# A change to a kernel

A Trainium2 kernel in raw Bass. Each change is traced through the code before it is run; then its result is given, and at the end why.

## The inputs

From the reference program:

~~~python
D_MODEL = 1024
BATCH = 1
SEQ = 128
DEPTH = 1
DEC_BATCH = 1
DEC_SEQ = 1024
PAST_LEN = 256
GRID_W = 64
CONV_W = D_MODEL // 2
DN_HEADS = 4
DK = 128
DV = 128
QK_W = DN_HEADS * DK
V_W = DN_HEADS * DV
D_MIX = CONV_W + V_W
D_FF = ((8 * D_MODEL // 3 + 127) // 128) * 128
CHUNK = 64
EPS = 1e-6
IN_COLS = 3 * CONV_W + 2 * QK_W + 2 * V_W + 4 * DN_HEADS
kernel_name = "hybrid_conv_gdn_diffusion_step"
_drawn_inputs = setup_inputs
def setup_inputs(seed: int = 0) -> dict:
    key = jax.random.key(seed)
    ks = jax.random.split(key, 24)
    nrm = lambda k, shape, s: jax.random.normal(k, shape, jnp.float32) * s
    dt = jnp.exp(jax.random.uniform(ks[10], (DEPTH, 2, DN_HEADS), jnp.float32,
                                    np.log(1e-3), np.log(1e-1)))
    return {
        "x_prompt": nrm(ks[0], (BATCH, SEQ, D_MODEL), 1.0),
        "x_sample": nrm(ks[1], (DEC_BATCH, DEC_SEQ, D_MODEL), 1.0),
        "state_deltanet": nrm(ks[2], (DEC_BATCH, DEPTH, 2, DN_HEADS, DK, DV), 0.3),
        "c": nrm(ks[3], (DEC_BATCH, D_MODEL), 1.0),
        "c_ctx": nrm(ks[4], (D_MODEL,), 1.0),
        "w_ada": nrm(ks[5], (DEPTH, D_MODEL, 6 * D_MODEL), 0.5 * D_MODEL ** -0.5),
        "b_ada": nrm(ks[6], (DEPTH, 6 * D_MODEL), 0.02),
        "norm1_w": 1.0 + nrm(ks[7], (DEPTH, D_MODEL), 0.02),
        "w_in": nrm(ks[8], (DEPTH, D_MODEL, IN_COLS), D_MODEL ** -0.5),
        "conv_a_w": nrm(ks[9], (DEPTH, 3, CONV_W), 0.5),
        "qkv_conv_w": nrm(ks[11], (DEPTH, 3, 2 * QK_W + V_W), 0.5),
        "a_log": jnp.log(jax.random.uniform(ks[12], (DEPTH, 2, DN_HEADS), jnp.float32, 1.0, 16.0)),
        "dt_bias": dt + jnp.log(-jnp.expm1(-dt)),
        "o_norm_w": 1.0 + nrm(ks[13], (DEPTH, DV), 0.02),
        "w_out": nrm(ks[14], (DEPTH, D_MIX, D_MODEL), D_MIX ** -0.5),
        "norm2_w": 1.0 + nrm(ks[15], (DEPTH, D_MODEL), 0.02),
        "w_up": nrm(ks[16], (DEPTH, D_MODEL, 2 * D_FF), D_MODEL ** -0.5),
        "ffn_conv_w": nrm(ks[17], (DEPTH, 3, 3, D_FF), 1.0 / 3.0),
        "w_down": nrm(ks[18], (DEPTH, D_FF, D_MODEL), D_FF ** -0.5),
        "final_norm_w": 1.0 + nrm(ks[19], (D_MODEL,), 0.02),
    }
def setup_inputs(seed=0):
    import zlib
    import numpy as np
    out = dict(_drawn_inputs(seed))
    spreads = {}
    factors = {'state_deltanet': 2.838, 'o_norm_w': 22.394, 'norm2_w': 8.0, 'final_norm_w': 8.153}
    for name, (base, spread) in spreads.items():
        noise = np.random.default_rng([zlib.crc32(name.encode()), seed]).standard_normal(out[name].shape)
        drawn = base * np.exp(spread * noise) if base else spread * noise
        out[name] = __import__('jax').numpy.asarray(drawn.astype(out[name].dtype))
    for name, factor in factors.items():
        out[name] = (out[name] * factor).astype(out[name].dtype)
    return out
~~~

## The kernel

This version passes the check below. Parts that the changes do not touch are left out, as marked.

~~~python
import numpy as np
import concourse.bass as bass
from concourse import mybir
from concourse.alu_op_type import AluOpType as ALU
F32 = mybir.dt.float32
F32R = mybir.dt.float32r
I32 = mybir.dt.int32
ACT = mybir.ActivationFunctionType
P = 128
D = 1024
KT = D // P
LAT, CTX = 1024, 128
# ... lines 13 to 18 stand in the diff
TT_ = T // P
CH = 64
DFF = 2816
FB = DFF // P
EPS = 1e-6
C_BADA, C_N1, C_N2, C_NF, C_CA, C_QK, C_ON, C_C, C_CC, C_FFN = 0, 48, 56, 64, 72, 84, 120, 121, 129, 137
# ... lines 25 to 32 left out
N_CONST = C_D32 + P
Q = 32
BIG = 1e30
N_ADA = 48
N_QKV, N_AB, N_CONV, N_GATE = 12, 1, 12, 4
N_Z = N_QKV + N_AB + N_CONV + N_GATE
N_OUT = 8
GROUPS = 5
# ... lines 41 to 44 left out
U_OUT = N_Z
U_FFN = U_OUT + N_OUT
U_TAIL = U_FFN + 1 + 12 * GROUPS
N_SPLIT = U_TAIL + 5
B_FFN = U_FFN
B_TAIL = B_FFN + 1 + 16 * GROUPS
ORDER = [4, 5, 6, 7, 12, 8, 9, 10, 11, 0, 1, 2, 3]
# ... lines 52 to 70 left out
class Tally:
    def __init__(self, sem):
        self.sem, self.n, self.i, self.per, self.n0 = sem, 0, None, 0, 0
    def inc(self, ins):
        ins.then_inc(self.sem, 1)
        self.n += 1
        return self.n
    def value(self, n=None):
        n = self.n if n is None else n
        return n if self.i is None else self.i * self.per + n
# ... lines 81 to 86 left out
def build(nc, const, preds, xT, s0, wts, y_out, s_out, yc_d, g_d):
    BLK = T * 4
    at = [16512]
    def place(name, shape, dt, off=None):
        n = 4
        for s in shape[1:]:
            n *= s
        if off is None:
            off = at[0]
            at[0] += (n + 31) // 32 * 32
        return nc.alloc_sbuf_tensor_at(name, shape, dt, offset=off)
    cst = place("cst", [P, N_CONST], F32)
    mod = place("mod", [P, 48, 2], F32)
    sc1 = place("sc1", [P, KT, 2], F32)
    sc2 = place("sc2", [P, KT, 2], F32)
# ... lines 102 to 104 left out
    biases = place("biases", [P, 4], F32)
# ... lines 106 to 109 left out
    def blk(n):
        return R0 + n * BLK
    assert blk(35) < 229344
    hH = place("hH", [P, KT, T], F32R, blk(0))
    hL = place("hL", [P, KT, T], F32R, blk(8))
    X = place("X", [P, KT, T], F32, blk(16))
# ... lines 116 to 150 left out
    SC = tail_place("SC", [P, TT_, 2, 20])
# ... lines 152 to 210 left out
    pH = place("pH", [P, 4, T], F32R, blk(24))
    pL = place("pL", [P, 4, T], F32R, blk(28))
    GS = (ROWS + 2) * (GRID + 2)
    G = place("G", [P, GS + ZC], F32, blk(32))
# ... lines 215 to 225 stand in the diff
    def mat(name):
        k = C_MAT + MATS.index(name) * P
        return cst[:, k:k + P]
    def bank3(side, n):
        return ps[:, 3 * side + n, 0:TW]
    q_d = nc.dram_tensor("q_d", (P, H, T), F32, kind="Internal").ap()
    tok_d = nc.dram_tensor("tok_d", (P, TT_, 2 * H, P), F32, kind="Internal").ap()
# ... lines 233 to 240 stand in the diff
             "pH_ready pL_ready pL_last y_ready dve_step act_step").split()
    loaded = "kv_in q_in gb_in lz_in og_in og_late".split()
    steps = ("r_mask q_decayed o_sq o_scaled gb_exp r_exp ke vnew tt_off tt_low o_ln o_rs o_add "
             "y_val tt_diag tx_diag z_copy state pt vb o_red o_sum o_final ks qs ty ds out trq q_sq q_sum qk fin zz tt21").split()
# ... lines 245 to 251 stand in the diff
        if n > 1:
            with eng.Fori(0, n) as i:
                for u in range(4):
                    body(i * 4 + (lo + u), lo + u, i)
        else:
            n = 0
        for w in range(lo + 4 * n, hi):
# ... lines 259 to 261 left out
    NG, BG, BT, KE, CD = range(0, 20, 4)
# ... lines 263 to 273 left out
    def heads(k):
        return ps[:, k, :].rearrange("p (h n) -> p h n", h=H)
    def lane_of(t, d):
        m = (t % 4) * 2 * H + d * H
        return slice(m, m + H)
    def field_of(t, d, f):
        return SC[:, t, d, f:f + H]
    def along(ap, n):
        return ap.unsqueeze(2).broadcast_to([ap.shape[0], ap.shape[1], n])
# ... lines 283 to 288 stand in the diff
        return x + 1 if x < LAST - 1 else x
    def bank_of(d):
        return range(4 * d, 4 * d + 4)
    def gate_tile(d, i):
# ... lines 293 to 299 left out
    with nc.Block() as block:
        @block.sync
        def _(sp):
            sp.dma_start(cst[:, 0:C_MAT], const[:, 0:C_MAT]).then_inc(s["cst_in"], 16)
            def load(w, w4, i):
                u = w - N_ADA if isinstance(w, int) else len(ORDER)
                src = N_ADA + ORDER[u] if u < len(ORDER) else w
                sp.dma_start(raw[:, w4 % RAW, :], wts[src]).then_inc(raw_in[w4 % RAW], 16)
            def ada_load(a):
                if a >= ARAW:
                    sp.wait_ge(s["ada_used"], a - ARAW + 1)
# ... lines 311 to 432 left out
                             yc_d[:, 4 * k + 2:4 * k + 4, :].bitcast(F32)).then_inc(s["ycB_in"], 16)
            for q in range(4):
                x_again(q)
            for d in range(2):
# ... lines 437 to 447 stand in the diff
            gp = nc.gpsimd
            def square(d, t, i):
                b = dl[d]
                seen(pool, "o_sum", d, i)
                done(gp.tensor_tensor(b["osq"][:], oTok[:, t], oTok[:, t], ALU.mult), "o_sq")
            def scale(d, t, i):
                b = dl[d]
                seen(pool, "o_rs", d, i + 1)
                done(gp.tensor_tensor(oTok[:, t], oTok[:, t], along(b["rs"][:], P), ALU.mult), "o_scaled")
# ... lines 457 to 481 left out
        def delta_act(act):
# ... lines 483 to 495 left out
            def key_end(d, y):
# ... lines 497 to 500 left out
                for h in range(H):
                    last = A(b["ke"][y % 2][:, h, :], b["kv"][:, h, :], ACT.Copy,
                             scale=SC[:, t, d, KE + h:KE + h + 1])
# ... lines 504 to 507 left out
            for x in range(-1, TT_):
# ... lines 509 to 523 left out
                if y < TT_:
# ... lines 525 to 527 left out
                    for d in range(2):
# ... lines 529 to 531 left out
                        for c in range(2):
                            r = slice(CH * c + Q * d, CH * c + Q * d + Q)
                            f = slice(CH * c + Q - Q * d, CH * c + 2 * Q - Q * d)
                            A(b["TT"][y % 2][r, :, f], ps[r, 1, o:o + P].rearrange("p (h n) -> p h n", h=H), ACT.Copy,
                              scale=-1.0)
# ... lines 537 to 558 left out
                if y < TT_:
                    for d in range(2):
                        own, other = rows_of(d), rows_of(1 - d)
                        seen(act, "tt21", d, y + 1)
                        src = ps[own, bank_of(d)[1], 2 * P:4 * P].rearrange("p (h n) -> p h n", h=H)
# ... lines 564 to 566 left out
        def delta_dve(dve):
# ... lines 568 to 580 left out
                    done(V.tensor_scalar(b["S"][:], heads(bank_of(d)[0]), 1.0, None, ALU.mult), "state")
                    return
                for h in range(H):
                    last = V.scalar_tensor_tensor(b["S"][:, h, :], b["S"][:, h, :], SC[:, t, d, CD + h:CD + h + 1],
                                                  heads(bank_of(d)[0])[:, h, :], ALU.mult, ALU.add)
# ... lines 586 to 605 left out
            def middle(y):
                dve.wait_ge(s["M1_ps"], y + 1)
                for c in range(2):
                    r = slice(CH * c, CH * c + Q)
                    src = ps[r, 1, 0:2 * P].rearrange("p (d h n) -> p d h n", d=2, h=H)
# ... lines 611 to 637 left out
            for x in range(-1, TT_):
# ... lines 639 to 671 left out
                if pre:
                    for d in range(2):
                        seen(dve, "zz", d, y + 1)
                        src = ps[0:CH, bank_of(d)[1], 0:2 * P].rearrange("p (h n) -> p h n", h=H)
# ... lines 676 to 687 left out
        def delta_pe(pe):
            M = nc.tensor.matmul
# ... lines 690 to 707 left out
            def solve(d, x):
                b = dl[d]
                src = b["Y"] if x < LAST else b["vb"]
# ... lines 711 to 896 left out
        def _(act):
# ... lines 898 to 900 left out
            act.wait_ge(s["sc_zero"], 1)
            for k, col in enumerate((C_C, C_CC)):
                last = A(scT[:, :, k], cst[:, col:col + KT], ACT.Tanh, scale=0.5)
            last.then_inc(s["act_step"], 1)
            def ada_rows(m):
                act.wait_ge(s["ada_used"], 8 * m + 8)
                if m >= 2:
                    act.wait_ge(s["modps_ready"], m - 1)
                A(modrow[:, m % 2, :], ps[:, ada_bank(m), :], ACT.Copy).then_inc(s["modrow_ready"], 1)
            astep = Tally(s["act_step"])
            astep.n = 1
            def square(k, b, sqb, total):
                if k == 0:
                    act.wait_ge(s[f"x_in{b // 2}"], 16)
                else:
                    xb = (U_OUT, B_TAIL + 3)[k - 1] + b
                    act.wait_ge(side_free[xb % 2], xb // 2 + 1)
                if b >= 3:
                    act.wait_ge(s["sq_used"], 6 * k + b - 2)
                if b < KT - 1:
                    A(sqb[:, b % 2, :] if b else total[:], X[:, b, :], ACT.Square).then_inc(s["sq_ready"], 1)
                else:
                    for n in range(NT):
                        c = slice(n * TW, n * TW + TW)
                        A(sqb[:, b % 2, c], X[:, b, c], ACT.Square).then_inc(s["sq_last"], 1)
            def norm_rstd(k, rs, side):
                for n in range(NT):
                    act.wait_ge(s["st_done"], NT * k + n + 1)
                    last = A(rs[:, n * TW:n * TW + TW], bank3(side, n), ACT.Ln, scale=1.0 / D, bias=biases[:, 0:1])
# ... lines 930 to 935 stand in the diff
                    act.wait_ge(s["u_ready"], 8 * k + b + 1)
                    A(hH[:, b, 0:LAT], ubuf[:, b % 2, 0:LAT], ACT.Identity, bias=mod[:, shift * 8 + b, 0:1])
                    A(hH[:, b, LAT:T], ubuf[:, b % 2, LAT:T], ACT.Identity,
                      bias=mod[:, shift * 8 + b, 1:2]).then_inc(s["hH_ready"], 1)
            for b in range(4):
                square(0, b, sq, ss)
            ada_rows(0)
            for b in range(4, KT):
# ... lines 944 to 946 left out
            def high(u, u4, i):
                act.wait_ge(raw_in[u4 % RAW], landed(u4, i))
                A(wH[:, u4 % 2, :], raw[:, u4 % RAW, :], ACT.Copy).then_inc(s["wh_ready"], 1)
# ... lines 950 to 962 left out
            def token_major(n):
                if n == 0:
                    act.wait_ge(s["abt_ready"], 1)
                    act.wait_ge(s["modps_ready"], 6)
                act.wait_ge(s["tok_ps"], n + 1)
# ... lines 968 to 1048 left out
            for j in range(4):
                for k in range(3):
# ... lines 1051 to 1053 left out
                    if k == 0:
# ... lines 1055 to 1058 left out
                        last.then_inc(side_free[b % 2], 1)
# ... lines 1060 to 1062 left out
                    if k == 2:
                        act.wait_ge(side_free[b % 2], b // 2 + 1)
# ... lines 1065 to 1068 left out
            for g in range(N_GATE):
                b = U_GATE + g
                act.wait_ge(s["blk_done"], b + 1)
# ... lines 1072 to 1075 left out
                if g:
                    act.wait_ge(side_free[(b - 1) % 2], (b - 1) // 2 + 1)
# ... lines 1078 to 1080 left out
            act.wait_ge(side_free[(N_Z - 1) % 2], (N_Z - 1) // 2 + 1)
# ... lines 1082 to 1084 left out
            seen(act, "o_final", 0, 5)
            seen(act, "o_final", 1, 4)
            for h in range(H):
                A(oH[:, h, :].rearrange("p (t n) -> p t n", n=P), oTok[:, :, h, :], ACT.Copy).then_inc(s["mixH"], 1)
# ... lines 1089 to 1097 stand in the diff
            def gt_block(f, side):
                if not isinstance(f, int) or f:
                    act.wait_ge(s["fc_done"], f)
                evac_rows(side, gs, gc, 1).then_inc(side_free[side], 1)
# ... lines 1102 to 1104 left out
            def p_high(f, f4, slot, side, nfree):
                act.wait_ge(side_free[side], nfree)
                A(pH[:, slot, :], fa[:, f4 % 2, :], ACT.Copy).then_inc(s["pH_ready"], 1)
            act.wait_ge(s["blk_done"], B_FFN + 1)
            high(U_FFN + 2, U_FFN + 2, 0)
            gt_block(0, B_FFN % 2)
            with act.Fori(0, GROUPS) as g:
                ub0, b0 = U_FFN + 1, B_FFN + 1
                for f in range(4):
                    act.wait_ge(s["blk_done"], g * 16 + (b0 + 2 * f + 1))
# ... lines 1115 to 1117 left out
                    act.wait_ge(s["blk_done"], g * 16 + (b0 + 2 * f + 2))
                    high(g * 12 + (ub0 + 2 * f + 3), ub0 + 2 * f + 3, g * 3)
                    p_high(g * 4 + f, f, f, (b0 + 2 * f + 1) % 2, g * 8 + ((b0 + 2 * f + 1) // 2 + 1))
                for j in range(4):
                    act.wait_ge(s["blk_done"], g * 16 + (b0 + 8 + 2 * j + 2))
                    high(g * 12 + (ub0 + 8 + j + 2), ub0 + 8 + j + 2, g * 3)
            f0 = 4 * GROUPS
            act.wait_ge(s["blk_done"], B_TAIL + 1)
            high(U_TAIL + 2, U_TAIL + 2, 0)
            gelu(f0, f0)
            gt_block(f0 + 1, B_TAIL % 2)
            act.wait_ge(s["blk_done"], B_TAIL + 2)
            high(U_TAIL + 3, U_TAIL + 3, 0)
            p_high(f0, f0, 0, (B_TAIL + 1) % 2, (B_TAIL + 1) // 2 + 1)
            gelu(f0 + 1, f0 + 1)
            act.wait_ge(s["blk_done"], B_TAIL + 3)
# ... lines 1134 to 1144 stand in the diff
            V.memset(biases[:, 0:1], EPS)
            V.memset(biases[:, 1:2], P * EPS * EPS)
            V.memset(biases[:, 2:3], 1.0).then_inc(s["bias_set"], 1)
            V.memset(scT[:], 0.0).then_inc(s["sc_zero"], 1)
            dve.wait_ge(s["cst_in"], 16)
            V.tensor_scalar(wqk[:], cst[:, C_QK:C_QK + 36], 0.5, None, ALU.mult)
            V.tensor_scalar(onw[:], cst[:, C_ON:C_ON + 1], 0.5, None, ALU.mult).then_inc(s["oz"], 1)
            dve.wait_ge(s["act_step"], 1)
# ... lines 1153 to 1155 left out
            last.then_inc(s["sc_ready"], 1)
            dve.wait_ge(s["sc_ready"], 1)
            V.tensor_scalar(scT[:, :, 0:2], scT[:, :, 0:2], 0.5, None, ALU.mult).then_inc(s["sc_ready"], 1)
            def add_bias(lo, hi, n):
                dve.wait_ge(s["modps_ready"], hi)
                V.tensor_tensor(mod[:, 8 * lo:8 * hi, :],
                                ps[:, 7, 16 * lo:16 * hi].rearrange("p (b k) -> p b k", k=2),
                                cst[:, C_BADA + 8 * lo:C_BADA + 8 * hi].unsqueeze(2).broadcast_to([P, 8 * (hi - lo), 2]),
                                ALU.add).then_inc(s["mod_ready"], 1)
                dve.wait_ge(s["mod_ready"], n)
            def scale_of(dst, row, col):
                V.scalar_tensor_tensor(dst[:], mod[:, 8 * row:8 * row + 8, :], 1.0,
                                       cst[:, col:col + 8].unsqueeze(2).broadcast_to([P, 8, 2]),
                                       ALU.add, ALU.mult).then_inc(s["mod_ready"], 1)
            def norm_apply(k, scl, ubuf, rs, shift):
                dve.wait_ge(s["rstd_ready"], k + 1)
                def u_of(b):
                    if b >= 2:
                        dve.wait_ge(s["hL_ready"], 8 * k + b - 1)
                    for which, (lo, hi) in enumerate(((0, LAT), (LAT, T))):
                        last = V.scalar_tensor_tensor(ubuf[:, b % 2, lo:hi], X[:, b, lo:hi], scl[:, b, which:which + 1],
                                                      rs[:, lo:hi], ALU.mult, ALU.mult)
                    last.then_inc(s["u_ready"], 1)
                u_of(0)
                for b in range(KT):
                    if b + 1 < KT:
                        u_of(b + 1)
                    dve.wait_ge(s["hH_ready"], 8 * k + b + 1)
                    dve.wait_ge(s["u_ready"], 8 * k + b + 1)
                    for which, (lo, hi) in enumerate(((0, LAT), (LAT, T))):
                        last = V.scalar_tensor_tensor(hL[:, b, lo:hi], ubuf[:, b % 2, lo:hi],
                                                      mod[:, shift * 8 + b, which:which + 1],
                                                      hH[:, b, lo:hi].bitcast(F32), ALU.add, ALU.subtract)
                    last.then_inc(s["hL_ready"], 1)
            def add_square(k, b, sqb, total):
                dve.wait_ge(s["sq_ready"], 7 * k + b + 1)
                if b > 1:
                    dve.wait_ge(s["sq_used"], 6 * k + b - 1)
                V.tensor_tensor(total[:], total[:], sqb[:, b % 2, :], ALU.add).then_inc(s["sq_used"], 1)
# ... lines 1195 to 1226 left out
                V.tensor_reduce(ssk[:, n, :], sqst[n % 2][:], mybir.AxisListType.X, ALU.add).then_inc(s["ssk_done"], 1)
# ... lines 1228 to 1350 left out
            for j in range(4):
# ... lines 1352 to 1377 left out
                dve.wait_ge(s["blk_done"], b + 1)
# ... lines 1379 to 1382 left out
                last.then_inc(side_free[b % 2], 1)
# ... lines 1384 to 1386 left out
            for g in range(N_GATE):
# ... lines 1388 to 1391 left out
                else:
                    dve.wait_ge(side_free[(b - 1) % 2], (b - 1) // 2 + 1)
# ... lines 1394 to 1396 left out
                last.then_inc(side_free[b % 2], 1)
                solve_lanes(b)
            delta_dve(dve)
            for h in range(H):
                dve.wait_ge(s["mixH"], h + 1)
                V.tensor_tensor(oL[:, h, :].rearrange("p (t n) -> p t n", n=P), oTok[:, :, h, :],
                                oH[:, h, :].bitcast(F32).rearrange("p (t n) -> p t n", n=P),
                                ALU.subtract).then_inc(s["mixL"], 1)
            def residual(b, side, ob, gate):
                xs = (lambda lo, hi: X[:, ob, lo:hi])
                for n in range(NT):
                    lo, hi = n * TW, min((n + 1) * TW, LAT)
                    last = V.scalar_tensor_tensor(xs(lo, hi), bank3(side, n)[:, 0:hi - lo], mod[:, gate * 8 + ob, 0:1],
                                                  xs(lo, hi), ALU.mult, ALU.add)
# ... lines 1411 to 1426 stand in the diff
            fch = Tally(s["dve_step"])
            def conv9(f, f4, side, nfree, beside=None):
                dve.wait_ge(side_free[side], nfree)
                dst = fa[:, f4 % 2, 0:LAT].rearrange("p (r c) -> p r c", c=GRID)
                dctx = fa[:, f4 % 2, LAT:T]
                w = (lambda t: cst[:, C_FFN + FB * t + f:C_FFN + FB * t + f + 1]) if isinstance(f, int) else \
                    (lambda t: cst[:, bass.ds(f + (C_FFN + FB * t), 1)])
                first = True
                for dy in range(3):
                    for dx in range(3):
                        src = gs[:, dy:dy + ROWS, dx:dx + GRID]
# ... lines 1438 to 1448 left out
                        else:
# ... lines 1450 to 1452 left out
                            dve.wait_ge(s["dve_step"], fch.value())
            def product(f, f4, side, ndone):
                dve.wait_ge(s["gelu_done"], f + 1)
                dve.wait_ge(s["blk_done"], ndone)
# ... lines 1457 to 1459 left out
                last.then_inc(side_free[side], 1)
            def p_low(f4, slot, nhigh):
                dve.wait_ge(s["pH_ready"], nhigh)
                V.tensor_tensor(pL[:, slot, :], fa[:, f4 % 2, :], pH[:, slot, :].bitcast(F32),
                                ALU.subtract).then_inc(s["pL_last"], 1)
            conv9(0, 0, B_FFN % 2, B_FFN // 2 + 1)
            def group(g, dyn):
                b0 = B_FFN + 1
                for f in range(4):
                    fi = g * 4 + f
                    bg = b0 + 2 * f
                    if f:
                        dve.wait_ge(s["pL_ready"], g * 3 + f)
                    elif dyn:
                        dve.wait_ge(s["pL_last"], g)
# ... lines 1475 to 1478 left out
                for ob in range(KT):
                    b = b0 + 8 + ob
                    dve.wait_ge(s["blk_done"], g * 16 + (b + 1))
                    residual(b, b % 2, ob, 5)
            group(0, False)
            with dve.Fori(1, GROUPS) as g:
                fch.enter(g - 1, 32)
                group(g, True)
                fch.leave(GROUPS - 1)
            f0 = 4 * GROUPS
            dve.wait_ge(s["pL_last"], GROUPS)
            conv9(f0 + 1, f0 + 1, B_TAIL % 2, B_TAIL // 2 + 1,
                  {5: lambda: product(f0, f0, (B_TAIL + 1) % 2, B_TAIL + 2)})
            product(f0 + 1, f0 + 1, (B_TAIL + 2) % 2, B_TAIL + 3)
            p_low(f0 + 1, 1, f0 + 2)
# ... lines 1494 to 1509 stand in the diff
            def ada_unit(a):
                m, kt = a // KT, a % KT
                if m >= 2 and kt == 0:
                    pe.wait_ge(s["modrow_ready"], m)
                pe.wait_ge(ada_in[a % ARAW], (a // ARAW + 1) * 16)
                for j in range(2):
                    o = Q * (2 * (kt % 2) + j)
                    last = M(ps[o:o + Q, ada_bank(m), :], scT[:, kt, :], araw[:, a % ARAW, 512 * j:512 * j + 512],
                             start=(kt < 2), stop=(kt >= KT - 2))
                last.then_inc(s["ada_used"], 1)
            def turn(m):
                pe.wait_ge(s["modrow_ready"], m + 1)
# ... lines 1522 to 1525 left out
                last.then_inc(s["modps_ready"], 1)
            def stats(k, total, last_sq, side):
                pe.wait_ge(s["sq_used"], 6 * k + 6)
                for n in range(NT):
                    M(bank3(side, n), mat("ones"), total[:, n * TW:n * TW + TW], start=True, stop=False)
                for n in range(NT):
                    pe.wait_ge(s["sq_last"], NT * k + n + 1)
                    M(bank3(side, n), mat("ones"), last_sq[:, n * TW:n * TW + TW], start=False,
                      stop=True).then_inc(s["st_done"], 1)
            pe.wait_ge(s["sc_ready"], 2)
            for a in range(14):
                ada_unit(a)
            turn(0)
            pe.wait_ge(s["mat_in"], 16)
            stats(0, ss, sq[:, 1, :], 0)
            for a in range(14, 2 * KT):
# ... lines 1542 to 1557 stand in the diff
                    ready(k)
                    last = product_step(side, k, kts, left, right)
                last.then_inc(s["blk_done"], 1)
            def h_of(k):
                return hH[:, k, :], hL[:, k, :]
            def w_of(u4):
                return lambda w, k: w[:, u4 % 2, k * P:k * P + P]
            def model_block(u, u4, free, ready, of=None):
                pe.wait_ge(s["wl_ready"], u + 1)
                if free[1] is not None:
                    pe.wait_ge(side_free[free[0]], free[1])
                product_block(free[0], KT, w_of(u4), of or h_of, ready)
            def model_pair(u, b, ready, of=None):
                for k in range(KT):
                    ready(k)
                    for o in range(2):
                        if k == 0:
                            pe.wait_ge(s["wl_ready"], u + o + 1)
                            if b + o >= 2:
                                pe.wait_ge(side_free[(b + o) % 2], (b + o) // 2)
                        last = product_step((b + o) % 2, k, KT, w_of(u + o), of or h_of)
                        if k == KT - 1:
                            last.then_inc(s["blk_done"], 1)
            no_wait = lambda k: None
# ... lines 1582 to 1584 left out
            def first_pair(k):
                pe.wait_ge(s["hL_ready"], k + 1)
                if k in (5, 7):
                    ada_group((k - 5) // 2)
            def ada_in_window(b, k):
                if b % 2 == 0 and b <= 8 and k == 5:
                    pe.wait_ge(s["mod_ready"], 1 + b // 2)
# ... lines 1592 to 1655 left out
            for b in (N_Z - 2, N_Z - 1):
                pe.wait_ge(side_free[b % 2], b // 2 + 1)
            delta_pe(pe)
            def mix_of(k):
# ... lines 1660 to 1663 left out
            def mix_ready(k):
# ... lines 1665 to 1679 left out
                if k == 3:
                    seen(pe, "o_scaled", 0, 5)
                    seen(pe, "o_final", 0, 4)
                    for h in range(H):
                        last = nc.tensor.transpose(ps[:, bank_of(1)[2], h * P:h * P + P], oTok[:, LAST, h, :], mat("ident"))
                    done(last, "fin")
# ... lines 1686 to 1697 stand in the diff
                left = lambda o: lambda w, k: w[:, u4 % 2, (k * width + o) * P:(k * width + o) * P + P]
                pe.wait_ge(s["wl_ready"], u + 1)
                if first:
                    pe.wait_ge(s["pL_ready"], nlow)
                    for o in range(2):
                        pe.wait_ge(side_free[(b + o) % 2], bdyn + (b + o) // 2)
                        for k in range(fis - 1):
                            product_step((b + o) % 2, k, fis, left(o), p_of)
                    pe.wait_ge(s["pL_last"], nlast)
                    for o in range(2):
                        product_step((b + o) % 2, fis - 1, fis, left(o), p_of).then_inc(s["blk_done"], 1)
                for o in range(2 if first else 0, width):
                    pe.wait_ge(side_free[(b + o) % 2], bdyn + (b + o) // 2)
                    product_block((b + o) % 2, fis, left(o), p_of, no_wait)
            with pe.Fori(0, GROUPS) as g:
                for k in range(1, 8):
                    u, b = U_FFN + 1 + k, B_FFN + 1 + k
                    model_block(g * 12 + u, u, (b % 2, g * 8 + b // 2), no_wait)
                for j in range(4):
                    u, b = U_FFN + 9 + j, B_FFN + 9 + 2 * j
                    down(g * 12 + u, u, b, g * 8, 4, 2, g * 3 + 3, g + 1, j == 0)
                u, b = U_FFN + 13, B_FFN + 17
# ... lines 1720 to 1729 stand in the diff
    from concourse.bass_utils import run_bass_kernel_spmd
    f = lambda a: np.asarray(a, dtype=np.float32)
    cols = lambda a: f(a).reshape(-1, P).T
    mats, preds, ind = constants()
    rep = lambda a: np.broadcast_to(f(a).reshape(1, -1), (P, 2 * H))
    const = np.ascontiguousarray(np.concatenate([
        cols(b_ada), cols(norm1_w), cols(norm2_w), cols(final_norm_w), cols(conv_a_w), cols(qkv_conv_w),
# ... lines 1737 to 1747 left out
    blk = lambda lo: unit(wi[:, lo:lo + P])
# ... lines 1749 to 1782 left out
~~~

## The check

Each version is built for the chip and then run in the instruction-level simulator with its race detector on. The run must end, and the outputs must be finite and agree with the reference within bounds. A version can fail by a data race, a semaphore race, a deadlock, NaN or inf, wrong values, a read of memory that it has not written, or a refusal by the build. The simulator fills memory that was never written with NaN and refuses most reads of bytes that still belong to an earlier tile.

## Change 1, to the kernel above

~~~diff
--- before.py
+++ after.py
@@ -13,6 +13,7 @@
 T = LAT + CTX
 TW = 384
 NT = T // TW
+LO = 2 * TW
 GRID = 64
 ROWS = LAT // GRID
 H = 4
@@ -215,11 +216,12 @@
     fa = place("fa", [P, 2, T], F32, blk(32) + ((GS + ZC) * 4 + 31) // 32 * 32)
     sq2 = place("sq2", [P, 2, T], F32, blk(28))
     rstd2 = place("rstd2", [P, T], F32, blk(31))
-    ub2 = place("ub2", [P, 2, T], F32, blk(24))
+    ub2 = place("ub2", [P, 2, T], F32, blk(33))
     ss2 = place("ss2", [P, T], F32, blk(30))
     ss3 = place("ss3", [P, T], F32, blk(5))
     sq3 = place("sq3", [P, 2, T], F32, blk(0))
     rstd3 = place("rstd3", [P, T], F32, blk(2))
+    sqr3 = place("sqr3", [P, KT, T - LO], F32, blk(8))
     ps = nc.alloc_psum_tensor("ps", [P, 8, 512], F32)
     def ada_bank(m):
         return 5 if m == 1 else 6
@@ -233,8 +235,8 @@
     grow_d = nc.dram_tensor("grow_d", (TT_ * 8, 2, P), F32, kind="Internal").ap()
     low_d = nc.dram_tensor("low_d", (CH, TT_, 2 * H * CH), F32, kind="Internal").ap()
     names = ("cst_in mat_in x_in0 x_in1 x_in2 x_in3 s0_in0 s0_in1 st_out0 st_out1 bias_set z_init ffn_init oz "
-             "wh_ready wl_ready ada_used modrow_ready modps_ready sc_zero mod_ready tok_ps tok_done tok_out0 tok_out1 ssk_done lnk_ready sc_ready sq_ready "
-             "sq_used sq_last st_done rstd_ready u_ready hH_ready hL_ready blk_done side_free0 side_free1 conv_step "
+             "wh_ready wl_ready ada_used modrow_ready modps_ready sc_zero mod_ready tok_ps tok_done tok_out0 tok_out1 ssk_done sc_ready sq_ready "
+             "sq_used sq_last sqr_ready sqr_used blk_first res_first res_last y_sent st_done rstd_ready u_ready hH_ready hL_ready blk_done side_free0 side_free1 conv_step "
              "conv_done tanh_done qkv_done yc_out0 yc_out1 yc_high yc_low gate_out gate_last abt_ready g_act g_dve g_pe sc_tab q_out grow_out "
              "level_in0 level_in1 level_in2 level_in3 low_in0 low_in1 low_out level_mask level_sum level_exp kk_done level_done lane0 lane1 lane2 lane_free solved "
              "og_end ycA_in ycB_in x2_in0 x2_in1 x2_in2 x2_in3 M1_ps M1_copy M2_ps mixH mixL fc_done gelu_done "
@@ -245,7 +247,6 @@
     s = {n: nc.alloc_semaphore(n) for n in names + steps + [f"{n}_{d}" for n in loaded for d in range(2)]}
     raw_in = [nc.alloc_semaphore(f"raw_in{k}") for k in range(RAW)]
     ada_in = [nc.alloc_semaphore(f"ada_in{k}") for k in range(ARAW)]
-    y_sent = [nc.alloc_semaphore(f"y_sent{b}") for b in range(KT)]
     side_free = [s["side_free0"], s["side_free1"]]
     def units(eng, lo, hi, body):
         n = (hi - lo) // 4
@@ -283,6 +284,8 @@
     def per_head(ap, h=H):
         return ap.unsqueeze(1).broadcast_to([ap.shape[0], h, ap.shape[1]])
     LAST = TT_ - 1
+    FIRST, REST = ((0, LO, 0),), ((LO, LAT, 0), (LAT, T, 1))
+    END_SIDE = (B_TAIL + 3 + 6) % 2
     def kk_bank(t):
         return 7 - t % 2
     def ended(x):
@@ -437,11 +440,13 @@
                 seen(sp, "state", d, LAST)
                 sp.dma_start(s_out[:, d, :, :], dl[d]["S"][:]).then_inc(s[f"st_out{d}"], 16)
             units(sp, ahead, N_UNITS, after_split)
+            for b in range(KT):
+                sp.wait_ge(s["y_ready"], b + 1)
+                sp.dma_start(y_out[:, b, 0:LO], X[:, b, 0:LO]).then_inc(s["y_sent"], 16)
             for b in range(0, KT, 2):
-                sp.wait_ge(s["y_ready"], b + 1)
-                sp.dma_start(y_out[:, b, :], X[:, b, :]).then_inc(y_sent[b], 16)
-            for b in range(KT):
-                sp.wait_ge(y_sent[b], 16)
+                sp.wait_ge(s["y_ready"], KT + b + 1)
+                sp.dma_start(y_out[:, b, LO:T], X[:, b, LO:T]).then_inc(s["y_sent"], 16)
+            sp.wait_ge(s["y_sent"], 16 * 2 * KT)
             for d in range(2):
                 sp.wait_ge(s[f"st_out{d}"], 16)
         def delta_pool(pool):
@@ -930,6 +935,39 @@
                 astep.inc(last)
                 act.wait_ge(s["act_step"], astep.value())
                 A(rs[:], rs[:], ACT.Exp, scale=-0.5).then_inc(s["rstd_ready"], 1)
+            def square_first(k, b, sqb, total):
+                if k == 1:
+                    act.wait_ge(s["res_first"], b - 5)
+                else:
+                    xb = B_TAIL + 3 + b
+                    act.wait_ge(side_free[xb % 2], xb // 2 + 1)
+                if b >= 3:
+                    act.wait_ge(s["sq_used"], 6 * k + b - 2)
+                if b < KT - 1:
+                    A(sqb[:, b % 2, 0:LO] if b else total[:, 0:LO], X[:, b, 0:LO], ACT.Square).then_inc(s["sq_ready"], 1)
+                else:
+                    for n in range(2):
+                        c = slice(n * TW, n * TW + TW)
+                        A(sqb[:, b % 2, c], X[:, b, c], ACT.Square).then_inc(s["sq_last"], 1)
+            def square_rest(k, b, dst):
+                if k == 1:
+                    act.wait_ge(side_free[(U_OUT + b) % 2], (U_OUT + b) // 2 + 1)
+                else:
+                    act.wait_ge(s["res_last"], b + 1)
+                A(dst, X[:, b, LO:T], ACT.Square).then_inc(s["sqr_ready" if b < KT - 1 else "sq_last"], 1)
+            def rstd_part(k, rs, side, ns):
+                for n in ns:
+                    act.wait_ge(s["st_done"], NT * k + n + 1)
+                    last = A(rs[:, n * TW:n * TW + TW], bank3(side, n), ACT.Ln, scale=1.0 / D, bias=biases[:, 0:1])
+                astep.inc(last)
+                act.wait_ge(s["act_step"], astep.value())
+                c = slice(ns[0] * TW, (ns[-1] + 1) * TW)
+                A(rs[:, c], rs[:, c], ACT.Exp, scale=-0.5).then_inc(s["rstd_ready"], 1)
+            def high_part(b, base, cols):
+                act.wait_ge(s["u_ready"], base + b + 1)
+                for lo, hi, which in cols:
+                    last = A(hH[:, b, lo:hi], ub2[:, b % 2, lo:hi], ACT.Identity, bias=mod[:, 24 + b, which:which + 1])
+                last.then_inc(s["hH_ready"], 1)
             def norm_high(k, ubuf, shift):
                 act.wait_ge(s["mod_ready"], 2)
                 for b in range(KT):
@@ -1089,9 +1127,22 @@
             for b in range(U_OUT, U_FFN):
                 act.wait_ge(s["blk_done"], b + 1)
                 high(b + 2, b + 2, 0)
-                square(1, b - U_OUT, sq2, ss2)
-            norm_rstd(1, rstd2, 1)
-            norm_high(1, ub2, 3)
+                if b < U_FFN - 2:
+                    square(1, b - U_OUT, sq2, ss2)
+                if b == U_FFN - 2:
+                    square_first(1, KT - 2, sq2, ss2)
+                    square_first(1, KT - 1, sq2, ss2)
+                    square_rest(1, KT - 2, sq2[:, 0, LO:T])
+                    rstd_part(1, rstd2, 1, (0, 1))
+            high_part(0, 8, FIRST)
+            square_rest(1, KT - 1, sq2[:, 1, LO:T])
+            for b in range(1, 4):
+                high_part(b, 8, FIRST)
+            rstd_part(1, rstd2, 1, (2,))
+            for b in range(4, KT):
+                high_part(b, 8, FIRST)
+            for b in range(KT):
+                high_part(b, 16, REST)
             gs = G[:, 0:GS].rearrange("p (r c) -> p r c", c=GRID + 2)
             gc = G[:, GS:GS + ZC]
             act.wait_ge(s["ffn_init"], 1)
@@ -1134,11 +1185,15 @@
             high(U_TAIL + 4, U_TAIL + 4, 0)
             p_high(f0 + 1, f0 + 1, 1, (B_TAIL + 2) % 2, (B_TAIL + 2) // 2 + 1)
             for b in range(KT):
-                square(2, b, sq3, ss3)
-            norm_rstd(2, rstd3, 1)
+                square_first(2, b, sq3, ss3)
+            for b in range(KT):
+                if b == 4:
+                    rstd_part(2, rstd3, END_SIDE, (0, 1))
+                square_rest(2, b, sqr3[:, b, :] if b else ss3[:, LO:T])
+            rstd_part(2, rstd3, END_SIDE, (2,))
             for b in range(1, KT, 2):
-                act.wait_ge(s["y_ready"], b + 1)
-                act.dma_start(y_out[:, b, :], X[:, b, :]).then_inc(y_sent[b], 16)
+                act.wait_ge(s["y_ready"], KT + b + 1)
+                act.dma_start(y_out[:, b, LO:T], X[:, b, LO:T]).then_inc(s["y_sent"], 16)
         @block.vector
         def _(dve):
             V = nc.vector
@@ -1411,16 +1466,73 @@
                 last = V.scalar_tensor_tensor(xs(LAT, T), bank3(side, NT - 1)[:, TW - CTX:TW],
                                               mod[:, gate * 8 + ob, 1:2], xs(LAT, T), ALU.mult, ALU.add)
                 last.then_inc(side_free[side], 1)
-            for ob in range(KT):
+            def residual_first(side, ob, gate):
+                for n in range(2):
+                    c = slice(n * TW, n * TW + TW)
+                    last = V.scalar_tensor_tensor(X[:, ob, c], bank3(side, n), mod[:, gate * 8 + ob, 0:1], X[:, ob, c],
+                                                  ALU.mult, ALU.add)
+                return last
+            def residual_rest(bank, ob, gate):
+                for lo, hi, which in REST:
+                    last = V.scalar_tensor_tensor(X[:, ob, lo:hi], ps[:, bank, lo - LO:hi - LO],
+                                                  mod[:, gate * 8 + ob, which:which + 1], X[:, ob, lo:hi], ALU.mult, ALU.add)
+                return last
+            def add_first(k, b, sqb, total):
+                dve.wait_ge(s["sq_ready"], 7 * k + b + 1)
+                if b > 1:
+                    dve.wait_ge(s["sq_used"], 6 * k + b - 1)
+                V.tensor_tensor(total[:, 0:LO], total[:, 0:LO], sqb[:, b % 2, 0:LO], ALU.add).then_inc(s["sq_used"], 1)
+            def add_rest(n, src, total):
+                dve.wait_ge(s["sqr_ready"], n)
+                V.tensor_tensor(total[:, LO:T], total[:, LO:T], src, ALU.add).then_inc(s["sqr_used"], 1)
+            def scaled(b, base, cols):
+                if b >= 2:
+                    dve.wait_ge(s["hL_ready"], base + b - 1)
+                for lo, hi, which in cols:
+                    last = V.scalar_tensor_tensor(ub2[:, b % 2, lo:hi], X[:, b, lo:hi], sc2[:, b, which:which + 1],
+                                                  rstd2[:, lo:hi], ALU.mult, ALU.mult)
+                last.then_inc(s["u_ready"], 1)
+            def low_part(b, base, cols):
+                dve.wait_ge(s["hH_ready"], base + b + 1)
+                dve.wait_ge(s["u_ready"], base + b + 1)
+                for lo, hi, which in cols:
+                    last = V.scalar_tensor_tensor(hL[:, b, lo:hi], ub2[:, b % 2, lo:hi], mod[:, 24 + b, which:which + 1],
+                                                  hH[:, b, lo:hi].bitcast(F32), ALU.add, ALU.subtract)
+                last.then_inc(s["hL_ready"], 1)
+            for ob in range(KT - 2):
                 b = U_OUT + ob
                 dve.wait_ge(s[f"x2_in{ob // 2}"], 16)
                 if ob > 1:
                     add_square(1, ob - 1, sq2, ss2)
                 dve.wait_ge(s["blk_done"], b + 1)
                 residual(b, b % 2, ob, 2)
-            dve.wait_ge(side_free[(U_FFN - 1) % 2], (U_FFN - 1) // 2 + 1)
-            norm_apply(1, sc2, ub2, rstd2, 3)
-            dve.wait_ge(s["hL_ready"], 16)
+            add_square(1, KT - 3, sq2, ss2)
+            dve.wait_ge(s[f"x2_in{KT // 2 - 1}"], 16)
+            for ob in (KT - 2, KT - 1):
+                dve.wait_ge(s["blk_first"], ob - 5)
+                residual_first((U_OUT + ob) % 2, ob, 2).then_inc(s["res_first"], 1)
+            add_first(1, KT - 2, sq2, ss2)
+            b = U_FFN - 2
+            dve.wait_ge(s["blk_done"], b + 1)
+            residual_rest(3 * (b % 2) + 2, KT - 2, 2).then_inc(side_free[b % 2], 1)
+            add_rest(1, sq2[:, 0, LO:T], ss2)
+            dve.wait_ge(s["rstd_ready"], 2)
+            dve.wait_ge(s["res_first"], 2)
+            scaled(0, 8, FIRST)
+            b += 1
+            dve.wait_ge(s["blk_done"], b + 1)
+            residual_rest(3 * (b % 2) + 2, KT - 1, 2).then_inc(side_free[b % 2], 1)
+            for b in range(KT):
+                if b + 1 < KT:
+                    scaled(b + 1, 8, FIRST)
+                low_part(b, 8, FIRST)
+            dve.wait_ge(s["rstd_ready"], 3)
+            scaled(0, 16, REST)
+            for b in range(KT):
+                if b + 1 < KT:
+                    scaled(b + 1, 16, REST)
+                low_part(b, 16, REST)
+            dve.wait_ge(s["hL_ready"], 24)
             V.memset(G[:], 0.0).then_inc(s["ffn_init"], 1)
             gs = G[:, 0:GS].rearrange("p (r c) -> p r c", c=GRID + 2)
             gc = G[:, GS:GS + ZC]
@@ -1494,16 +1606,32 @@
             for ob in range(KT):
                 b = B_TAIL + 3 + ob
                 if ob == KT - 1:
-                    add_square(2, KT - 2, sq3, ss3)
-                dve.wait_ge(s["blk_done"], b + 1)
-                residual(b, b % 2, ob, 5)
+                    add_first(2, KT - 2, sq3, ss3)
+                dve.wait_ge(s["blk_first"], 2 + ob + 1)
+                residual_first(b % 2, ob, 5).then_inc(side_free[b % 2], 1)
                 if 1 < ob < KT - 1:
-                    add_square(2, ob - 1, sq3, ss3)
-            dve.wait_ge(side_free[(B_TAIL + 10) % 2], (B_TAIL + 10) // 2 + 1)
-            dve.wait_ge(s["rstd_ready"], 3)
-            for b in range(KT):
-                V.scalar_tensor_tensor(X[:, b, :], X[:, b, :], cst[:, C_NF + b:C_NF + b + 1], rstd3[:],
-                                       ALU.mult, ALU.mult).then_inc(s["y_ready"], 1)
+                    add_first(2, ob - 1, sq3, ss3)
+            def last_third(ob):
+                dve.wait_ge(s["blk_done"], B_TAIL + 3 + ob + 1)
+                residual_rest((2, 5, 6, 7)[ob % 4], ob, 5).then_inc(s["res_last"], 1)
+            for ob in range(3):
+                last_third(ob)
+            add_rest(3, sqr3[:, 1, :], ss3)
+            last_third(3)
+            add_rest(4, sqr3[:, 2, :], ss3)
+            for ob in range(4, 7):
+                last_third(ob)
+            for b in (3, 4):
+                add_rest(b + 2, sqr3[:, b, :], ss3)
+            last_third(7)
+            for b in (5, 6):
+                add_rest(b + 2, sqr3[:, b, :], ss3)
+            for n, (lo, hi) in enumerate(((0, LO), (LO, T))):
+                dve.wait_ge(s["rstd_ready"], 4 + n)
+                dve.wait_ge(s["res_last"], KT)
+                for b in range(KT):
+                    V.scalar_tensor_tensor(X[:, b, lo:hi], X[:, b, lo:hi], cst[:, C_NF + b:C_NF + b + 1], rstd3[:, lo:hi],
+                                           ALU.mult, ALU.mult).then_inc(s["y_ready"], 1)
         @block.tensor
         def _(pe):
             M = nc.tensor.matmul
@@ -1542,16 +1670,26 @@
                 ada_unit(a)
             turn(1)
             pe.wait_ge(s["mod_ready"], 2)
-            def product_step(side, k, kts, left, right):
+            def stats_part(k, total, last_sq, side, ns):
+                if 0 in ns:
+                    pe.wait_ge(s["sq_used"], 6 * k + 6)
+                else:
+                    pe.wait_ge(s["sqr_used"], 1 if k == 1 else KT - 1)
+                for n in ns:
+                    M(bank3(side, n), mat("ones"), total[:, n * TW:n * TW + TW], start=True, stop=False)
+                for n in ns:
+                    pe.wait_ge(s["sq_last"], NT * k + n + 1)
+                    M(bank3(side, n), mat("ones"), last_sq(n), start=False, stop=True).then_inc(s["st_done"], 1)
+            def product_step(side, k, kts, left, right, ns=range(NT), bank=None):
                 rh, rl = right(k)
                 for w, lo in ((wH, False), (wL, True)):
                     lhs = left(w, k)
-                    for n in range(NT):
+                    for n in ns:
                         c = slice(n * TW, n * TW + TW)
-                        last = M(bank3(side, n), lhs, rh[:, c], start=(k == 0 and not lo),
-                                 stop=(lo and k == kts - 1))
+                        out = bank3(side, n) if bank is None else ps[:, bank, 0:TW]
+                        last = M(out, lhs, rh[:, c], start=(k == 0 and not lo), stop=(lo and k == kts - 1))
                         if not lo:
-                            M(bank3(side, n), lhs, rl[:, c], start=False, stop=False)
+                            M(out, lhs, rl[:, c], start=False, stop=False)
                 return last
             def product_block(side, kts, left, right, ready):
                 for k in range(kts):
@@ -1686,12 +1824,35 @@
                 if k >= 4:
                     pe.wait_ge(s["mixL"], k - 3)
             model_pair(U_OUT, U_OUT, mix_ready, mix_of)
-            for u in range(U_OUT + 2, U_FFN):
+            for u in range(U_OUT + 2, U_FFN - 2):
                 model_block(u, u, (u % 2, u // 2), no_wait, mix_of)
-            pe.wait_ge(side_free[(B_FFN - 2) % 2], (B_FFN - 2) // 2 + 1)
-            stats(1, ss2, sq2[:, 1, :], 1)
-            pe.wait_ge(s["rstd_ready"], 2)
-            model_pair(U_FFN, B_FFN, lambda k: pe.wait_ge(s["hL_ready"], 9 + k))
+            def pair_first(u, b, ready, of, signal):
+                for k in range(KT):
+                    ready(k)
+                    for o in range(2):
+                        if k == 0:
+                            pe.wait_ge(s["wl_ready"], u + o + 1)
+                            pe.wait_ge(side_free[(b + o) % 2], (b + o) // 2)
+                        last = product_step((b + o) % 2, k, KT, w_of(u + o), of, (0, 1))
+                        if k == KT - 1 and signal:
+                            last.then_inc(s["blk_first"], 1)
+            u = U_FFN - 2
+            pair_first(u, u, no_wait, mix_of, True)
+            for o in range(2):
+                for k in range(KT):
+                    last = product_step((u + o) % 2, k, KT, w_of(u + o), mix_of, (2,))
+                last.then_inc(s["blk_done"], 1)
+                if o == 0:
+                    stats_part(1, ss2, lambda n: sq2[:, 1, n * TW:n * TW + TW], 1, (0, 1))
+            pe.wait_ge(side_free[u % 2], u // 2 + 1)
+            stats_part(1, ss2, lambda n: sq2[:, 1, n * TW:n * TW + TW], 1, (2,))
+            pair_first(U_FFN, B_FFN, lambda k: pe.wait_ge(s["hL_ready"], 9 + k), h_of, False)
+            for k in range(KT):
+                pe.wait_ge(s["hL_ready"], 17 + k)
+                for o in range(2):
+                    last = product_step((B_FFN + o) % 2, k, KT, w_of(U_FFN + o), h_of, (2,))
+                    if k == KT - 1:
+                        last.then_inc(s["blk_done"], 1)
             def p_of(k):
                 return pH[:, k, :], pL[:, k, :]
             def down(u, u4, b, bdyn, fis, width, nlow, nlast, first):
@@ -1720,10 +1881,32 @@
                 model_block(g * 12 + u, u, (b % 2, g * 8 + b // 2), no_wait)
             for k in range(1, 3):
                 model_block(U_TAIL + k, U_TAIL + k, ((B_TAIL + k) % 2, (B_TAIL + k) // 2), no_wait)
-            for j in range(2):
-                down(U_TAIL + 3 + j, U_TAIL + 3 + j, B_TAIL + 3 + 4 * j, 0, 2, 4, 3 * GROUPS + 1, GROUPS + 1, j == 0)
-            pe.wait_ge(side_free[(B_TAIL + 9) % 2], (B_TAIL + 9) // 2 + 1)
-            stats(2, ss3, sq3[:, 1, :], 1)
+            u, b = U_TAIL + 3, B_TAIL + 3
+            def last_left(ob):
+                return lambda w, k: w[:, (u + ob // 4) % 2, (k * 4 + ob % 4) * P:(k * 4 + ob % 4) * P + P]
+            pe.wait_ge(s["wl_ready"], u + 1)
+            pe.wait_ge(s["pL_ready"], 3 * GROUPS + 1)
+            for ob in range(2):
+                pe.wait_ge(side_free[(b + ob) % 2], (b + ob) // 2)
+                product_step((b + ob) % 2, 0, 2, last_left(ob), p_of, (0, 1))
+            pe.wait_ge(s["pL_last"], GROUPS + 1)
+            for ob in range(KT):
+                if ob == 4:
+                    pe.wait_ge(s["wl_ready"], u + 2)
+                if ob > 1:
+                    pe.wait_ge(side_free[(b + ob) % 2], (b + ob) // 2)
+                    product_step((b + ob) % 2, 0, 2, last_left(ob), p_of, (0, 1))
+                product_step((b + ob) % 2, 1, 2, last_left(ob), p_of, (0, 1)).then_inc(s["blk_first"], 1)
+            for ob in range(KT):
+                if ob >= 4:
+                    pe.wait_ge(s["res_last"], ob - 3)
+                for k in range(2):
+                    last = product_step(0, k, 2, last_left(ob), p_of, (2,), (2, 5, 6, 7)[ob % 4])
+                last.then_inc(s["blk_done"], 1)
+                if ob == 2:
+                    stats_part(2, ss3, lambda n: sq3[:, 1, n * TW:n * TW + TW], END_SIDE, (0, 1))
+            pe.wait_ge(s["res_last"], KT)
+            stats_part(2, ss3, lambda n: sqr3[:, KT - 1, :], END_SIDE, (2,))
 def kernel(x_prompt, x_sample, state_deltanet, c, c_ctx, w_ada, b_ada, norm1_w, w_in, conv_a_w, qkv_conv_w,
            a_log, dt_bias, o_norm_w, w_out, norm2_w, w_up, ffn_conv_w, w_down, final_norm_w):
     import concourse.bacc as bacc
~~~

### Trace

1. The diff, in order.
 - `LO = 768` is new. `ub2` moves from blk(24) to blk(33). `sqr3` is new at blk(8), [P, 8, 384].
 - `lnk_ready` and the eight `y_sent{b}` go. `sqr_ready`, `sqr_used`, `blk_first`, `res_first`, `res_last` and one `y_sent` come.
 - `FIRST`, `REST` and `END_SIDE` are new.
 - Sync stores y in two column parts.
 - ScalarE gets `square_first`, `square_rest`, `rstd_part`, `high_part`, and new orders around norm 2 and the final norm.
 - VectorE gets `residual_first`, `residual_rest`, `add_first`, `add_rest`, `scaled`, `low_part`, and new orders.
 - TensorE gets `stats_part`, `product_step` with `ns` and `bank`, `pair_first`, and a tail whose last thirds use banks 2, 5, 6, 7.

2. Constants. N_Z = 29, U_OUT = 29, U_FFN = B_FFN = 37, U_TAIL = 98, B_TAIL = 118. `END_SIDE` = 127 % 2 = 1. `REST` is 768:1024 and 1024:1152, so `ps[:, bank, lo - LO:hi - LO]` reads 0:256 and 256:384, the 384 columns that `product_step(..., (2,))` writes. Shapes agree.

3. Is the `y_sent` total right? Sync sends 8 first parts and 4 rests, ScalarE sends 4 rests: 16 DMAs times 16 = 256. The wait asks for 16 * 2 * 8 = 256, the full total, so no subset of increments meets it. It closes.

4. Does `ub2` at blk(33) hit live bytes? It overlaps the end of G and `fa`. G is cleared after `hL_ready` 24, which follows every `low_part`, and each of those waited on `hH_ready`. Earlier tenants of blk(33) are declared in left-out lines, so nothing is concluded about them.

5. Norm 2, PSUM. `pair_first(35, 35)` waits side 1 >= 17 (block 33) and side 0 >= 18 (block 34). `stats_part(1, ..., 1, (0, 1))` restarts banks 3 and 4 after `sq_used` >= 12. That twelfth increment is `add_first(1, 6)`, behind `sq_ready` 14, behind ScalarE's wait on `res_first` >= 1, so block 35's first part has been read. Bank 5 is restarted only after side_free[1] >= 18, posted by `residual_rest(5, 6, 2)`. Block 37 refills banks 3 and 4 after `hL_ready` >= 9, which follows `rstd_ready` >= 2 and so both Ln reads; bank 5 waits for `hL_ready` >= 17, behind `rstd_ready` 3. Bank conflicts are ruled out here.

6. Norm 2, counts. `sq_ready` gains 7 (six from `square`, one from `square_first`). `sq_used` gains 6. `sq_last` reaches 4, 5, then 6 with `square_rest(1, 7)`. `st_done` reaches 4, 5, 6. `rstd_ready` is 2, then 3. `sqr_ready` is 1 and `sqr_used` is 1. `u_ready`, `hH_ready` and `hL_ready` run 9..16 and 17..24 against bases 8 and 16. All agree.

7. Could VectorE read its own unfinished X in `scaled`? For FIRST, `res_first` >= 2 is waited. For REST, `rstd_ready` >= 3 follows PE's side_free wait for block 35 and ScalarE's for block 36. Could hH be written while block 36 still reads its operands? ScalarE's `high_part(0, ...)` follows `blk_done` >= 37, and `low_part` follows the same value on VectorE. Both close.

8. `add_rest(1, ...)` on `ss2[:, LO:T]`: the last writer is `add_square(1, 5)`, `sq_used` 11. `sqr_ready` 1 comes from ScalarE after `square_first(1, 7)` waited `sq_used` >= 11. Ordered.

9. Tail, PSUM. Block 121 waits side 1 >= 60 and block 122 waits side 0 >= 61, so banks 2 and 5 are free for the thirds. Third ob = 4 waits `res_last` >= 1 before reusing bank 2, and ob = 7 waits >= 4 for bank 7. `stats_part` at ob == 2 restarts banks 3 and 4 after `sq_used` >= 18, which follows side_free of block 127. No cycle: thirds 0, 1, 2 need no `res_last`, and VectorE's first parts wait for `blk_first`, 3 to 10, and stand behind `add_first` calls whose `sq_ready` ScalarE posts after first parts and adds that stand earlier on VectorE. `last_left` gives slots 1 and 0 with index `k * 4 + ob % 4`, the old width-4 layout.

10. Tail, the sum over columns LO:T. ScalarE's `square_rest(2, 0)` writes `ss3[:, LO:T]` (`sqr_ready` 2), and b = 1..6 post 3..8. VectorE runs `add_rest(3)`, `last_third(3)`, `add_rest(4)`, thirds 4 to 6, `add_rest(5)`, `add_rest(6)`, `last_third(7)`, `add_rest(7)`, `add_rest(8)`. The counts match and `sqr_used` ends at 7 = KT - 1.

11. Is each `add_rest` ordered behind the one before? Its lines are `dve.wait_ge(s["sqr_ready"], n)` and `V.tensor_tensor(total[:, LO:T], total[:, LO:T], src, ALU.add).then_inc(s["sqr_used"], 1)`. It reads and rewrites the sum that its predecessor wrote. `add_first` beside it has `dve.wait_ge(s["sq_used"], 6 * k + b - 1)` for exactly that dependency; `add_rest` has no wait on `sqr_used`.

12. Does `sqr_ready` supply the order indirectly? Take `add_rest(6)` after `add_rest(5)`. `sqr_ready` 6 is `square_rest(2, 4)`, which waited `res_last` >= 5, posted by `last_third(4)`. That instruction stands before `add_rest(5)` on VectorE, so its completion says nothing about `add_rest(5)`. ScalarE never waits on `sqr_used`; PE waits on it only at 7. Likewise `add_rest(4)` gets `sqr_ready` 4 behind `res_last` 3, which precedes `add_rest(3)`. `add_rest(8)` gets `sqr_ready` 8 behind `res_last` 7, which precedes `add_rest(7)`. Every such edge is missing.

13. Does VectorE's own order cover it? The Trainium skill's page "VectorE: DVE Perf Modes" states that the drain does not make a same-engine read-after-write safe, and that the tail of the previous op's output can be read stale without a semaphore. `add_rest(5)` and `add_rest(6)` are adjacent, and so are 7 and 8. The surrounding kernel waits on its own engine's semaphore for such chains: `sq_used`, `dve_step` in `conv9`, `act_step` between Ln and Exp. The dependency on `ss3[:, LO:T]` is therefore unordered.

14. Remaining places. `rstd_ready` 4 and 5, `res_last` >= 8 and `y_ready` 1..16 match their waits. `sqr3` at blk(8) is written after the last hL readers, blocks 119 and 120. No fault there.

15. Weighing. No deadlock, bad count or illegal operand was found. The missing self-wait in the tail's `add_rest` chain holds on every schedule, since no semaphore path joins the pairs. The race detector should report a read-after-write on `ss3` before any value comparison matters.

Verdict before the run: it fails with a data race (chance of passing: 7 in 100).

### Result

The version failed with a data race.

~~~text
RaceCondition: Single-core race (core 0)
READ(ss3_161) without proper synchronization with prior op WRITE(ss3_161) which is DVE instruction #1391, but this READ is only synchronized with DVE instructions through #1390.
Prior Instruction I-4701 : DVE TensorTensor wait:S[sqr_ready]>=3 out=[dt.float32@ss3_161_set+768:[[1152, 128], [1, 384]]] in=[dt.float32@ss3_161_set+768:[[1152, 128], [1, 384]], dt.float32@sqr3_164_set+384:[[3072, 128], [1, 384]]] op=AluOpType.add  update:S[sqr_used]++1
Current Instruction I-4706 : DVE TensorTensor wait:S[sqr_ready]>=4 out=[dt.float32@ss3_161_set+768:[[1152, 128], [1, 384]]] in=[dt.float32@ss3_161_set+768:[[1152, 128], [1, 384]], dt.float32@sqr3_164_set+768:[[3072, 128], [1, 384]]] op=AluOpType.add  update:S[sqr_used]++1
~~~

## Trying a fix

Steps 11 to 13 found this fault. The prior writer, #1391 with `sqr_ready` >= 3, is `add_rest(3, ...)`; the current reader, with `sqr_ready` >= 4, is `add_rest(4, ...)`, synchronized only through #1390. The repair tried here waits for the predecessor's own `sqr_used`, whose count is n - 2.

~~~diff
--- before.py
+++ after.py
@@ -1485,4 +1485,6 @@
             def add_rest(n, src, total):
                 dve.wait_ge(s["sqr_ready"], n)
+                if n > 3:
+                    dve.wait_ge(s["sqr_used"], n - 2)
                 V.tensor_tensor(total[:, LO:T], total[:, LO:T], src, ALU.add).then_inc(s["sqr_used"], 1)
             def scaled(b, base, cols):
~~~

`add_rest(1)` posts 1 and `add_rest(3)` posts 2, so calls 4 to 8 wait for 2 to 6, each the count of the call before. All these increments stand earlier on VectorE, so no cycle arises, and later ones are ordered after the wait. TensorE's final 7 is unchanged. The remaining risk is a second fault in the tail behind this first stop, in the bank rotation or the split stores; the printed waits appear to cover both. Chance of passing: 88 in 100.

The patched version passed the check.

The run confirms that the added wait gives the order the detector asked for, and that no second fault shows in this check (it was not run on a chip). The patch cures the fault: each of calls 4 to 8 waits for exactly the previous add, and n = 1 and n = 3 get no wait. It gives up only VectorE's freedom to start an add before its predecessor completes. The printed code shows no other place to mend.

## Why change 1 failed

A VectorE instruction that reads what an earlier VectorE instruction wrote needs a wait or an explicit drain between them: the check enforces this, and the Trainium skill's page "VectorE: DVE Perf Modes" states that the automatic DRAIN after each op does not make such a read safe. Before the change, `add_square` covered all columns and carried the `sq_used` wait.

Chip harm is unclear. That page measured one intervening DVE op removing the staleness, and the reported pair has `last_third(3)` between. Calls 5 and 6, and 7 and 8, have none, but the measured cases are a scalar operand and a tail read, not an equal-range add.

The trace in hindsight. The forecast was right. Step 11 decided it by setting `add_rest` beside `add_first`, and step 12 by tracing `sqr_ready` back to a `res_last` posted before the earlier add. Step 12 works through three of the five links; a recount of the other two, 4 to 5 and 6 to 7, finds them unordered as well. Step 12 also says that PE waits on `sqr_used` only at 7; `stats_part` waits for 1 in norm 2 too, which orders none of the tail's adds. Step 13 leaves out that the cited page found one intervening DVE op enough, so its chip argument is weaker for the reported pair. Step 4 left open the earlier tenants of blk(33), which rest on left-out lines; the patched version keeps `ub2` there and passed, so that doubt is settled for the check.

To carry over. When a running sum on VectorE is split into a new helper, check that each add stands behind an explicit drain after the previous add, or waits for a semaphore that follows the completion of the previous add: that add's own, or another whose increment is ordered behind it, as `sqr_ready` 1 is in norm 2. A producer's semaphore that is ordered only behind an instruction before that add does not do.
